# Second FFN matmul's last group, output normalisation and store, and the order of the Vector engine's setup and first modulation products

A Trainium2 kernel in raw Bass, reviewed for correctness before it was run.

## The reference

~~~python
import math
import jax, jax.numpy as jnp
from jax import lax
import numpy as np
D_MODEL = 2048
BATCH = 1
SEQ = 256
DEPTH = 1
CHUNK = 64
N_MIXERS = 3
HEAD_DIM = 64
ROPE_THETA = 10000.0
MAX_START_FRAME = 4096
RMS_EPS = 1e-6
SUBLN_EPS = 1e-5
MASK_VALUE = -1e30
SWA_WINDOW = 128
SWA_WINDOW_CHUNKS = SWA_WINDOW // CHUNK
SWA_Q_HEADS = D_MODEL // HEAD_DIM
SWA_KV_HEADS = 8
SWA_GROUP = SWA_Q_HEADS // SWA_KV_HEADS
DIFF_HEADS = D_MODEL // (2 * HEAD_DIM)
DIFF_Q_BLOCK = 128
RWKV_HEAD = 64
RWKV_HEADS = D_MODEL // RWKV_HEAD
RWKV_DECAY_LORA = 96
RWKV_AAA_LORA = 96
RWKV_GATE_LORA = 256
RWKV_LNX_EPS = 64e-5
FFN_HIDDEN = ((8 * D_MODEL // 3 + 255) // 256) * 256
N_SWA_LAYERS = (DEPTH + N_MIXERS - 1) // N_MIXERS
N_DIFF_LAYERS = (DEPTH + N_MIXERS - 2) // N_MIXERS
N_RWKV_LAYERS = DEPTH // N_MIXERS
kernel_name = "hybrid_swa_diff_rwkv7_adaln_sandwich"
def rms_norm(x, g, eps=RMS_EPS):
    xf = x.astype(jnp.float32)
    y = xf * lax.rsqrt(jnp.mean(xf * xf, axis=-1, keepdims=True) + eps)
    return (y * g.astype(jnp.float32)).astype(x.dtype)
def rope_tables(positions):
    inv_freq = 1.0 / (ROPE_THETA ** (jnp.arange(0, HEAD_DIM, 2, dtype=jnp.float32) / HEAD_DIM))
    ang = positions.astype(jnp.float32)[..., None] * inv_freq
    return jnp.cos(ang)[:, :, None, :], jnp.sin(ang)[:, :, None, :]
def apply_rope(x, cos, sin):
    x1, x2 = jnp.split(x.astype(jnp.float32), 2, axis=-1)
    return jnp.concatenate([x1 * cos - x2 * sin, x2 * cos + x1 * sin], axis=-1).astype(x.dtype)
def swa_sink_attention(h, w_qkv, w_o, sinks, cos, sin):
    B, T, _ = h.shape
    nc = T // CHUNK
    dq = SWA_Q_HEADS * HEAD_DIM
    dkv = SWA_KV_HEADS * HEAD_DIM
    qkv = h @ w_qkv
    q = qkv[..., :dq].reshape(B, T, SWA_Q_HEADS, HEAD_DIM)
    k = qkv[..., dq:dq + dkv].reshape(B, T, SWA_KV_HEADS, HEAD_DIM)
    v = qkv[..., dq + dkv:].reshape(B, T, SWA_KV_HEADS, HEAD_DIM)
    q = apply_rope(q, cos, sin) * (HEAD_DIM ** -0.5)
    k = apply_rope(k, cos, sin)
    qb = q.reshape(B, nc, CHUNK, SWA_KV_HEADS, SWA_GROUP, HEAD_DIM)
    kb = k.reshape(B, nc, CHUNK, SWA_KV_HEADS, HEAD_DIM)
    vb = v.reshape(B, nc, CHUNK, SWA_KV_HEADS, HEAD_DIM)
    def band(t):
        parts = [jnp.pad(t, ((0, 0), (j, 0), (0, 0), (0, 0), (0, 0)))[:, :nc]
                 for j in range(SWA_WINDOW_CHUNKS - 1, -1, -1)]
        return jnp.concatenate(parts, axis=2)
    k_band, v_band = band(kb), band(vb)
    s = jnp.einsum('bnqhgd,bnkhd->bnhgqk', qb, k_band, preferred_element_type=jnp.float32)
    slot_chunk = jnp.arange(SWA_WINDOW_CHUNKS * CHUNK) // CHUNK
    key_chunk = jnp.arange(nc)[:, None] - (SWA_WINDOW_CHUNKS - 1 - slot_chunk)[None, :]
    s = jnp.where((key_chunk >= 0)[None, :, None, None, None, :], s, MASK_VALUE)
    sink = sinks.astype(jnp.float32).reshape(SWA_KV_HEADS, SWA_GROUP)[None, None, :, :, None, None]
    sink = jnp.broadcast_to(sink, s.shape[:-1] + (1,))
    p = jax.nn.softmax(jnp.concatenate([s, sink], axis=-1), axis=-1)[..., :-1]
    o = jnp.einsum('bnhgqk,bnkhd->bnqhgd', p.astype(v_band.dtype), v_band)
    return o.reshape(B, T, dq) @ w_o
def diff_attention(h, w_qkv, w_o, lam, subln_g, cos, sin, layer_idx):
    B, T, _ = h.shape
    H = DIFF_HEADS
    q, k, v = jnp.split(h @ w_qkv, 3, axis=-1)
    q = apply_rope(q.reshape(B, T, 2 * H, HEAD_DIM), cos, sin) * (HEAD_DIM ** -0.5)
    k = apply_rope(k.reshape(B, T, 2 * H, HEAD_DIM), cos, sin)
    v = v.reshape(B, T, H, 2 * HEAD_DIM)
    lam_init = 0.8 - 0.6 * math.exp(-0.3 * layer_idx)
    lf = lam.astype(jnp.float32)
    lam_full = jnp.exp(jnp.sum(lf[0] * lf[1])) - jnp.exp(jnp.sum(lf[2] * lf[3])) + lam_init
    key_chunk = jnp.arange(T) // CHUNK
    nq = T // DIFF_Q_BLOCK
    q_blocks = jnp.moveaxis(q.reshape(B, nq, DIFF_Q_BLOCK, 2 * H, HEAD_DIM), 1, 0)
    def block(args):
        qb, blk = args
        s = jnp.einsum('bqhd,bkhd->bhqk', qb, k, preferred_element_type=jnp.float32)
        q_chunk = (blk * DIFF_Q_BLOCK + jnp.arange(DIFF_Q_BLOCK)) // CHUNK
        s = jnp.where(key_chunk[None, :] <= q_chunk[:, None], s, MASK_VALUE)
        p = jax.nn.softmax(s, axis=-1).reshape(B, H, 2, DIFF_Q_BLOCK, T)
        a = p[:, :, 0] - lam_full * p[:, :, 1]
        return jnp.einsum('bhqk,bkhe->bqhe', a.astype(v.dtype), v)
    o = lax.map(block, (q_blocks, jnp.arange(nq)))
    o = jnp.moveaxis(o, 0, 1).reshape(B, T, H, 2 * HEAD_DIM)
    o = rms_norm(o, subln_g, SUBLN_EPS) * (1.0 - lam_init)
    return o.reshape(B, T, H * 2 * HEAD_DIM) @ w_o
def rwkv7_time_mix(h, mu, w_rkv, w_o, w0, w1, w2, a0, a1, a2, g1, g2, k_k, k_a, r_k, lnx_g, lnx_b):
    B, T, D = h.shape
    H, N = RWKV_HEADS, RWKV_HEAD
    xx = jnp.pad(h, ((0, 0), (1, 0), (0, 0)))[:, :-1] - h
    xr, xw, xk, xv, xa, xg = [h + xx * mu[i] for i in range(6)]
    r = xr @ w_rkv[0]
    k = xk @ w_rkv[1]
    v = xv @ w_rkv[2]
    w = -jax.nn.softplus(-(w0 + jnp.tanh(xw @ w1) @ w2).astype(jnp.float32)) - 0.5
    decay = jnp.exp(-jnp.exp(w))
    a = jax.nn.sigmoid((a0 + (xa @ a1) @ a2).astype(jnp.float32))
    g = jax.nn.sigmoid(xg @ g1) @ g2
    kk = (k * k_k).astype(jnp.float32).reshape(B, T, H, N)
    kk = kk / jnp.maximum(jnp.linalg.norm(kk, axis=-1, keepdims=True), 1e-12)
    k = k.astype(jnp.float32) * (1.0 + (a - 1.0) * k_a.astype(jnp.float32))
    def heads(t):
        return t.astype(jnp.float32).reshape(B, T, H, N)
    rf, kf, vf = heads(r), heads(k), heads(v)
    def step(S, inp):
        r_t, w_t, k_t, v_t, kk_t, a_t = inp
        sa = jnp.einsum('bhij,bhj->bhi', S, -kk_t)
        S = (S * w_t[:, :, None, :] + sa[..., None] * (kk_t * a_t)[:, :, None, :]
             + v_t[..., None] * k_t[:, :, None, :])
        return S, jnp.einsum('bhij,bhj->bhi', S, r_t)
    tm = lambda t: jnp.moveaxis(t, 1, 0)
    S0 = jnp.zeros((B, H, N, N), jnp.float32)
    _, y = lax.scan(step, S0, (tm(rf), tm(heads(decay)), tm(kf), tm(vf), tm(kk), tm(heads(a))))
    y = jnp.moveaxis(y, 0, 1)
    mean = jnp.mean(y, axis=-1, keepdims=True)
    var = jnp.mean(jnp.square(y - mean), axis=-1, keepdims=True)
    yn = ((y - mean) * lax.rsqrt(var + RWKV_LNX_EPS)).reshape(B, T, D) * lnx_g + lnx_b
    bonus = (jnp.sum(rf * kf * r_k, axis=-1, keepdims=True) * vf).reshape(B, T, D)
    return ((yn + bonus).astype(h.dtype) * g) @ w_o
def swiglu(h, w_in, w_out):
    gate, up = jnp.split(h @ w_in, 2, axis=-1)
    return (jax.nn.silu(gate) * up) @ w_out
def setup_inputs(seed: int = 0) -> dict:
    key = jax.random.key(seed)
    keys = iter(jax.random.split(key, 40))
    f32 = jnp.float32
    D, F = D_MODEL, FFN_HIDDEN
    def nrm(shape, scale):
        return jax.random.normal(next(keys), shape, f32) * scale
    x = nrm((BATCH, SEQ, D), 1.0)
    c = nrm((BATCH, D), 1.0)
    start = jax.random.randint(next(keys), (BATCH, 1), 0, MAX_START_FRAME, dtype=jnp.int32)
    positions = start + jnp.arange(SEQ, dtype=jnp.int32)[None, :]
    na, nb, ncc = N_SWA_LAYERS, N_DIFF_LAYERS, N_RWKV_LAYERS
    swa_out = (SWA_Q_HEADS + 2 * SWA_KV_HEADS) * HEAD_DIM
    return {
        "x": x,
        "c": c,
        "positions": positions,
        "mod_w": nrm((DEPTH, D, 6 * D), 0.5 * D ** -0.5),
        "mod_b": nrm((DEPTH, 6 * D), 0.02),
        "norm_g": 1.0 + nrm((DEPTH, 4, D), 0.05),
        "ffn_w_in": nrm((DEPTH, D, 2 * F), D ** -0.5),
        "ffn_w_out": nrm((DEPTH, F, D), F ** -0.5),
        "swa_w_qkv": nrm((na, D, swa_out), D ** -0.5),
        "swa_w_o": nrm((na, SWA_Q_HEADS * HEAD_DIM, D), (SWA_Q_HEADS * HEAD_DIM) ** -0.5),
        "swa_sinks": nrm((na, SWA_Q_HEADS), 1.0),
        "diff_w_qkv": nrm((nb, D, 3 * D), D ** -0.5),
        "diff_w_o": nrm((nb, D, D), D ** -0.5),
        "diff_lambda": nrm((nb, 4, HEAD_DIM), 0.1),
        "diff_subln_g": 1.0 + nrm((nb, 2 * HEAD_DIM), 0.05),
        "rwkv_mu": jax.random.uniform(next(keys), (ncc, 6, D), f32),
        "rwkv_w_rkv": nrm((ncc, 3, D, D), D ** -0.5),
        "rwkv_w_o": nrm((ncc, D, D), D ** -0.5),
        "rwkv_w0": jax.random.uniform(next(keys), (ncc, D), f32, minval=-6.0, maxval=-1.0),
        "rwkv_w1": nrm((ncc, D, RWKV_DECAY_LORA), D ** -0.5),
        "rwkv_w2": nrm((ncc, RWKV_DECAY_LORA, D), 0.1 * RWKV_DECAY_LORA ** -0.5),
        "rwkv_a0": nrm((ncc, D), 0.1),
        "rwkv_a1": nrm((ncc, D, RWKV_AAA_LORA), D ** -0.5),
        "rwkv_a2": nrm((ncc, RWKV_AAA_LORA, D), 0.1 * RWKV_AAA_LORA ** -0.5),
        "rwkv_g1": nrm((ncc, D, RWKV_GATE_LORA), D ** -0.5),
        "rwkv_g2": nrm((ncc, RWKV_GATE_LORA, D), RWKV_GATE_LORA ** -0.5),
        "rwkv_k_k": 0.85 + nrm((ncc, D), 0.05),
        "rwkv_k_a": 1.0 + nrm((ncc, D), 0.05),
        "rwkv_r_k": nrm((ncc, RWKV_HEADS, RWKV_HEAD), 0.1),
        "rwkv_lnx_g": 1.0 + nrm((ncc, D), 0.05),
        "rwkv_lnx_b": nrm((ncc, D), 0.02),
    }
def reference(x, c, positions, mod_w, mod_b, norm_g, ffn_w_in, ffn_w_out,
              swa_w_qkv, swa_w_o, swa_sinks,
              diff_w_qkv, diff_w_o, diff_lambda, diff_subln_g,
              rwkv_mu, rwkv_w_rkv, rwkv_w_o, rwkv_w0, rwkv_w1, rwkv_w2,
              rwkv_a0, rwkv_a1, rwkv_a2, rwkv_g1, rwkv_g2,
              rwkv_k_k, rwkv_k_a, rwkv_r_k, rwkv_lnx_g, rwkv_lnx_b):
    cos, sin = rope_tables(positions)
    cond = jax.nn.silu(c)
    for i in range(DEPTH):
        mod = cond @ mod_w[i] + mod_b[i]
        sh_m, sc_m, gt_m, sh_f, sc_f, gt_f = jnp.split(mod[:, None, :], 6, axis=-1)
        h = rms_norm(x, norm_g[i, 0]) * (1.0 + sc_m) + sh_m
        kind, j = i % N_MIXERS, i // N_MIXERS
        if kind == 0:
            y = swa_sink_attention(h, swa_w_qkv[j], swa_w_o[j], swa_sinks[j], cos, sin)
        elif kind == 1:
            y = diff_attention(h, diff_w_qkv[j], diff_w_o[j], diff_lambda[j], diff_subln_g[j],
                               cos, sin, i)
        else:
            y = rwkv7_time_mix(h, rwkv_mu[j], rwkv_w_rkv[j], rwkv_w_o[j], rwkv_w0[j], rwkv_w1[j],
                               rwkv_w2[j], rwkv_a0[j], rwkv_a1[j], rwkv_a2[j], rwkv_g1[j],
                               rwkv_g2[j], rwkv_k_k[j], rwkv_k_a[j], rwkv_r_k[j],
                               rwkv_lnx_g[j], rwkv_lnx_b[j])
        x = x + gt_m * rms_norm(y, norm_g[i, 1])
        h = rms_norm(x, norm_g[i, 2]) * (1.0 + sc_f) + sh_f
        x = x + gt_f * rms_norm(swiglu(h, ffn_w_in[i], ffn_w_out[i]), norm_g[i, 3])
    return x
_drawn_inputs = setup_inputs
def setup_inputs(seed=0):
    import zlib
    import numpy as np
    out = dict(_drawn_inputs(seed))
    spreads = {}
    factors = {'swa_sinks': 8.0}
    for name, (base, spread) in spreads.items():
        noise = np.random.default_rng([zlib.crc32(name.encode()), seed]).standard_normal(out[name].shape)
        drawn = base * np.exp(spread * noise) if base else spread * noise
        out[name] = __import__('jax').numpy.asarray(drawn.astype(out[name].dtype))
    for name, factor in factors.items():
        out[name] = (out[name] * factor).astype(out[name].dtype)
    return out
~~~

## The kernel before

This version passed the check below.

Parts that the change does not touch are left out, as marked.

~~~python
from contextlib import ExitStack
import concourse.bass as bass
from concourse import mybir
P = 128
F32 = mybir.dt.float32
F32R = mybir.dt.float32r
I32 = mybir.dt.int32
ACT = mybir.ActivationFunctionType
ALU = mybir.AluOpType
AX = mybir.AxisListType
D = 2048
T = 256
HB = T // P
KT = D // P
N = 512
NB = D // N
HD = 64
HALF = HD // 2
CHUNK = 64
QH = D // HD
KVH = 8
KVW = KVH * HD
F = 5632
FB = F // N
FT = F // P
SCALE = float(HD) ** -0.5
RMS_EPS = 1e-6
MASKED = -1e30
WP = 4
WRING = 4
SRING = 2
MP = 2
MPN = KT // MP
MRING = 4
G_KV, G_Q0, G_ATT, G_WO, G_F1 = 0, 8, 12, 28, 40
G_F2 = G_F1 + 2 * WP * FB
SH_M, SC_M, GT_M, SH_F, SC_F, GT_F = (NB * n for n in range(6))
PI_IN = 3.1415925
TWO_PI = (6.28125, 0.0019350051879882812, 3.0199188e-07)
ROUND = 12582912.0
def after(q, s, n=1):
    return q + (s + n) // 4, (s + n) % 4
def build(nc, x, cT, pos, invf, mod_w, modbT, gT, w_qkv, w_o, sinks, w_in, w_out, out):
    with ExitStack() as ctx:
        def sb(name, shape, dt=F32):
            return ctx.enter_context(nc.sbuf_tensor(name, shape, dt))
        def sem(name):
            return ctx.enter_context(nc.semaphore(name))
# ... lines 49 to 79 left out
        ctx.enter_context(nc.sbuf_tensor("arena", [P, 80 * 256], F32))
# ... lines 81 to 98 left out
        rtmp = at("rtmp", 62, [P, HB, N])
        y = at("y", 32, [P, HB, D])
        x1 = at("x1", 48, [P, HB, D])
        grow = at("grow", 64, [P, D])
        diag1 = at("diag1", 72, [P, 8, P])
        junk = at("junk", 76, [P, N])
        hf = at("hf", 76, [P, 2, 4 * P])
        guT = at("guT", 0, [P, FT, T])
        diag3 = at("diag3", 44, [P, 8, P])
        sg = at("sg", 72, [P, HB, N])
        gu = at("gu", 76, [P, HB, N])
        ps = ctx.enter_context(nc.psum_tensor("ps", [P, 8, N], F32))
        w_loaded = [sem(f"w_loaded{s}") for s in range(WRING)]
        hi_done, lo_done, lop_done = sem("hi_done"), sem("lo_done"), sem("lop_done")
        pe_done = sem("pe_done")
        m_loaded = [sem(f"m_loaded{s}") for s in range(MRING)]
        acc_step = sem("acc_step")
        joined, reduced, mod_added = sem("joined"), sem("reduced"), sem("mod_added")
        c_in, k_in, x_in, x1_in = sem("c_in"), sem("k_in"), sem("x_in"), sem("x1_in")
        consts = sem("consts")
        id_zero, id_done = sem("id_zero"), sem("id_done")
        silu_c = sem("silu_c")
        setup = sem("setup")
        sines = sem("sines")
        tables = sem("tables")
# ... lines 124 to 130 left out
            sem(n) for n in ("sc_pe", "sc_read", "rmax", "m_ready", "es_sum", "es_done"))
        p_exp, den_sum, r_ready, p_act, p_pool = (
            sem(n) for n in ("p_exp", "den_sum", "r_ready", "p_act", "p_pool"))
        pt_pe, pt_act = sem("pt_pe"), sem("pt_act")
        pv_pe, oThi_done, oT_ready = sem("pv_pe"), sem("oThi_done"), sem("oT_ready")
        vc, diag_done, diag_pe, grow_done = sem("vc"), sem("diag_done"), sem("diag_pe"), sem("grow_done")
        ysq, ychain, yms, yrs, z_done = sem("ysq"), sem("ychain"), sem("yms"), sem("yrs"), sem("z_done")
        x1_done, x1sq, n2_act, n2_dve, n2_pe = (sem(n) for n in ("x1_done", "x1sq", "n2_act", "n2_dve", "n2_pe"))
        hf2, hhi2, h2_ready, h2p_ready, a2 = (sem(n) for n in ("hf2", "hhi2", "h2_ready", "h2p_ready", "a2"))
        f_half, silu_done, gu_done, gu_pe, guT_done = (
            sem(n) for n in ("f_half", "silu_done", "gu_done", "gu_pe", "guT_done"))
        gk_hi, gk_lo = sem("gk_hi"), sem("gk_lo")
        y2_half, y2sq, y2ms, y2rs, y2_step, stored = (
            sem(n) for n in ("y2_half", "y2sq", "y2ms", "y2rs", "y2_step", "stored"))
        MCOL0, MCOL, MCOL2 = 6, 5, 7
        block = ctx.enter_context(nc.Block())
        @block.sync
        def _(sp):
            def load_w(q, s, src, first=False):
                if not first:
                    for done in (hi_done, lo_done, lop_done):
                        sp.wait_ge(done, 4 * q + s - 3)
                sp.dma_start(raw[:, s], src).then_inc(w_loaded[s], 16)
            def load_m(n, j, col=None, first=False):
                if not first:
                    sp.wait_ge(acc_step, MP * (MPN * n + j - 3))
                c = n if col is None else col
                src = mod_w.rearrange("(j t p) n -> j p t n", p=P, t=MP)[j][:, :, bass.ds(c * N, N)]
                sp.dma_start(mraw[:, j % 4], src).then_inc(m_loaded[j % 4], 16)
            def block_src(w, r, col):
                return w.rearrange("(r t p) n -> r p t n", p=P, t=WP)[r][:, :, bass.ds(col, N)]
            sp.dma_start(ccol[:, :], cT).then_inc(c_in, 16)
            def load_first_w(g):
                load_w(g // 4, g % 4, block_src(w_qkv, g // 3, (D, D + KVW, 0)[g % 3]), first=g < 4)
# ... lines 165 to 180 left out
            load_w(3, 2, block_src(w_qkv, 2, N))
            def beside(i, w, cols, n, last=False):
                for k in range(16):
                    if k == 7:
# ... lines 185 to 204 left out
            load_w(10, 0, block_src(w_in, 0, 0))
            sp.wait_ge(oT_ready, 8)
            for b in range(HB):
                sp.dma_start(x1[:, b], x[b * P:(b + 1) * P, :]).then_inc(x1_in, 16)
            for s in range(1, 4):
                load_w(10, s, block_src(w_in, s, 0))
# ... lines 211 to 218 left out
            f1_ahead(0, False)
            with sp.Fori(1, 5) as i:
                f1_ahead(i, True)
            with sp.Fori(5, FB - 1) as i:
                f1_ahead(i, False)
            for s in range(4):
                load_w(11 + 2 * (FB - 1), s, block_src(w_in, s, F + (FB - 1) * N))
            with sp.Fori(0, FT // 4) as i:
                for s in range(4):
                    src = w_out.rearrange("(k s p) (a n) -> s p k a n", p=P, s=4, n=N)[s][:, bass.ds(i, 1)]
                    load_w(G_F2 // 4 + i, s, src)
            for b in range(HB):
                for e in range(2):
                    sp.wait_ge(y2_step, 6 * b + 4 + e + 1)
                    cs = slice(e * D // 2, (e + 1) * D // 2)
                    sp.dma_start(out[b * P:(b + 1) * P, cs], x1[:, b, cs]).then_inc(stored, 16)
            sp.wait_ge(stored, 16 * 2 * HB)
        @block.scalar
        def _(act):
            A = nc.scalar.activation
            def hi(q, s):
                act.wait_ge(w_loaded[s], 16 * (q + 1))
                if not (isinstance(q, int) and 4 * q + s < SRING):
                    act.wait_ge(pe_done, 4 * q + s - 1)
                A(whi[:, s % 2], raw[:, s], ACT.Copy).then_inc(hi_done, 1)
            for dst, src in ((posi, pos), (freq, invf), (gcol, gT), (mbias, modbT), (sinkp, sinks)):
                act.dma_start(dst[:], src).then_inc(k_in, 16)
            for b in range(HB):
                act.dma_start(x0[:, b], x[b * P:(b + 1) * P, :]).then_inc(x_in, 16)
            act.wait_ge(c_in, 16)
            A(ccol[:, :], ccol[:, :], ACT.Silu).then_inc(silu_c, 1)
            act.wait_ge(x_in, 32)
            for b in range(HB):
                A(nT[:, 8 * b:8 * b + 8].rearrange("p k t -> p (k t)"), x0[:, b], ACT.Square,
                  accum_out=ssq[:, b, 0:1]).then_inc(xsq, 1)
            for b in range(HB):
                act.wait_ge(xrs, b + 1)
                A(x0[:, b], x0[:, b], ACT.Copy, scale=rstd[:, b:b + 1]).then_inc(xn, 1)
            for b in range(HB):
                for r in range(4):
                    act.wait_ge(xt, 4 * b + r + 1)
                    A(nT[:, 4 * r:4 * r + 4, b * P:(b + 1) * P],
                      ps[:, 4 * b + r].rearrange("p (k t) -> p k t", t=P), ACT.Copy).then_inc(nT_done, 1)
            act.wait_ge(setup, 12)
            A(ropeC[:, :, 0:HALF], ropeC[:, :, 0:HALF], ACT.Sin).then_inc(sines, 1)
            A(ropeS[:, :, HALF:], ropeS[:, :, HALF:], ACT.Sin).then_inc(sines, 1)
            def half_ready(sig, count, q, b):
                if b == 0:
                    act.wait_ge(sig, count)
                else:
                    act.wait_ge(pe_done, 4 * q + 4)
            for c in range(4):
                act.wait_ge(hf_done, c + 1)
                A(hThi[:, 4 * c:4 * c + 4], nT[:, 4 * c:4 * c + 4], ACT.Copy).then_inc(hhi_done, 1)
                for g in range(3 * c, 3 * c + 3):
                    hi(g // 4, g % 4)
            for e, dst in enumerate((qs, vr, qs)):
                for b in range(HB):
                    act.wait_ge(half_done if b == 0 else pe_done, e + 1 if b == 0 else 10 + e)
                    if e == 2 and b == 0:
                        act.wait_ge(rope_c, 1)
                    A(dst[:, b], ps[:, 2 * e + b], ACT.Copy).then_inc(half_evac, 1)
                if e == 0:
                    hi(3, 0)
            def probs(i, u, between=None):
                act.wait_ge(m_ready, 2 * i + u + 1)
                for b in range(HB):
# ... lines 286 to 391 left out
            act.wait_ge(yrs, 4)
            A(y[:, 1, 0:D // 2], x1[:, 1, 0:D // 2], ACT.Copy, scale=rstd[:, 3:4]).then_inc(n2_act, 1)
            h2_hi(2, 3, 4, 5)
            hi(10, 2)
            h2_hi(6, 7)
            def f1(i, first, tail):
                q = 10 + 2 * i
                for u in range(2):
                    for s in range(4):
# ... lines 401 to 404 left out
                        if u == 0 and s == 1 and not first:
                            act.wait_ge(gu_pe, 2 * i - 1)
                            A(guT[:, bass.ds(4 * i - 4, 4), 0:P],
                              ps[:, 6].rearrange("p (k t) -> p k t", t=P), ACT.Copy).then_inc(guT_done, 1)
                        if u == 0 and s == 3:
                            if not first:
                                act.wait_ge(gu_done, 2 * i)
                            for b in range(HB):
                                half_ready(f_half, 2 * i + 1, q, b)
                                A(sg[:, b], ps[:, b], ACT.Silu).then_inc(silu_done, 1)
                        if tail and u == 1 and s in (0, 2):
                            grow_evac(s // 2, 4, 4)
            def gk(i, s):
                act.wait_ge(pe_done, G_F2 + 4 * i + s - 3)
                if isinstance(i, int) and i == 0 and s == 0:
                    act.wait_ge(guT_done, 2 * (FB - 1))
                A(hThi[:, s], guT[:, bass.ds(4 * i + s, 1)].rearrange("p k t -> p (k t)"),
                  ACT.Copy).then_inc(gk_hi, 1)
# ... lines 423 to 425 left out
            f1(FB - 1, False, True)
            act.wait_ge(gu_pe, 2 * FB - 1)
            A(guT[:, 4 * FB - 4:4 * FB, 0:P], ps[:, 6].rearrange("p (k t) -> p k t", t=P),
              ACT.Copy).then_inc(guT_done, 1)
            q2 = G_F2 // 4
            def f2(i, end=False):
                for s in range(4):
                    if s < 3:
                        gk(i, s + 1)
                        hi(*after(q2 + i, s))
                    elif not end:
                        gk(i + 1, 0)
                        hi(*after(q2 + i, s))
            f2(0)
            with act.Fori(1, FT // 4 - 1) as i:
                f2(i)
            act.wait_ge(guT_done, 2 * FB)
            f2(FT // 4 - 1, end=True)
            for b in range(HB):
                act.wait_ge(y2_half, b + 1)
                A(guT[:, 8 * b:8 * b + 8].rearrange("p k t -> p (k t)"),
                  ps[:, 4 * b:4 * b + 4].rearrange("p a n -> p (a n)"), ACT.Square,
                  accum_out=stat[:, 2 + b:3 + b]).then_inc(y2sq, 1)
        @block.vector
        def _(dve):
            V = nc.vector
            def lo(q, s):
                dve.wait_ge(hi_done, 4 * q + s + 1)
                V.tensor_tensor(wlo[:, s % 2, 0:2], raw[:, s, 0:2], whi[:, s % 2, 0:2].bitcast(F32),
                                ALU.subtract).then_inc(lo_done, 1)
            def mod(n, j, a, waits):
                dve.wait_ge(m_loaded[j % 4], 16 * (2 * n + j // 4 + 1))
                if j == 0 and waits is not None:
                    dve.wait_ge(reduced, waits)
                for t in range(MP):
# ... lines 461 to 469 left out
            def mod_add(n, bank=MCOL):
                dve.wait_ge(reduced, n + 1)
                V.tensor_tensor(modT[:, bass.ds(4 * n, 4)], ps[:, bank, 0:4], mbias[:, bass.ds(4 * n, 4)],
                                ALU.add).then_inc(mod_added, 1)
            count = [0]
            def link(ins):
                count[0] += 1
                ins.then_inc(setup, 1)
                dve.wait_ge(setup, count[0])
            V.memset(ones[:, :], 1.0)
            V.memset(mhalf[:, :], -0.5)
            V.memset(mask[0:CHUNK, 0:2 * CHUNK], 0.0)
            V.memset(mask[CHUNK:P, CHUNK:], 0.0)
            V.memset(mask[CHUNK:P, 0:CHUNK], MASKED)
            V.memset(mask[0:CHUNK, 2 * CHUNK:], MASKED).then_inc(consts, 1)
            dve.wait_ge(k_in, 80)
            link(V.tensor_copy(posf[:, :], posi[:, :]))
            link(V.tensor_tensor(ropeS[:, :, HALF:], posf[:, :].unsqueeze(2).broadcast_to([P, HB, HALF]),
                                 freq[:, :].unsqueeze(1).broadcast_to([P, HB, HALF]), ALU.mult))
            link(V.tensor_scalar(sinkn[:, :], sinkp[:, :], -1.0, None, ALU.mult))
            turns = ropeC[:, :, HALF:]
            ang, angc = ropeS[:, :, HALF:], ropeC[:, :, 0:HALF]
            link(V.tensor_scalar(angc, ang, 0.0, None, ALU.add))
            for r, shift in ((ang, 0.0), (angc, 0.25)):
                link(V.tensor_scalar(turns, r, 1.0 / (2.0 * 3.141592653589793), shift, ALU.mult, ALU.add))
                link(V.tensor_scalar(turns, turns, ROUND, -ROUND, ALU.add, ALU.add))
                for part in TWO_PI:
                    link(V.scalar_tensor_tensor(r, turns, -part, r, ALU.mult, ALU.add))
            link(V.tensor_scalar(angc, angc, 1.5707963267948966, PI_IN, ALU.add, ALU.min))
            link(V.tensor_scalar(angc, angc, -PI_IN, None, ALU.max))
            link(V.tensor_scalar(ang, ang, PI_IN, -PI_IN, ALU.min, ALU.max))
            assert count[0] == SETUP_ANGLES
            dve.wait_ge(xsq, 2)
            V.tensor_scalar(stat[:, 12:14], ssq[:, :, 0], 1.0 / D, RMS_EPS, ALU.mult, ALU.add).then_inc(xms, 1)
            dve.wait_ge(silu_c, 1)
            def first_mod(n, js):
                for j in js:
                    mod(n, j, n % 2, n - 1 if n >= 2 else None)
            def modulate(c):
                ks = slice(4 * c, 4 * c + 4)
                dve.wait_ge(reduced, 2 * c + 2)
                V.tensor_tensor(modT[:, 0:2 * KT].rearrange("p (s k) -> p s k", s=2)[:, :, ks],
                                ps[:, MCOL0, 0:8].rearrange("p (s k) -> p s k", s=2),
                                mbias[:, 0:2 * KT].rearrange("p (s k) -> p s k", s=2)[:, :, ks],
                                ALU.add).then_inc(mod_added, 2)
                dve.wait_ge(mod_added, 2 * c + 2)
                V.scalar_tensor_tensor(acol[:, ks], modT[:, KT + 4 * c:KT + 4 * c + 4], 1.0, gcol[:, 0, ks],
                                       ALU.add, ALU.mult).then_inc(a1, 1)
                dve.wait_ge(a1, c + 1)
                for k in range(4 * c, 4 * c + 4):
# ... lines 520 to 522 left out
            def h_lo(c):
                dve.wait_ge(hhi_done, c + 1)
                V.tensor_tensor(hTlo[:, 4 * c:4 * c + 4], nT[:, 4 * c:4 * c + 4],
                                hThi[:, 4 * c:4 * c + 4].bitcast(F32), ALU.subtract).then_inc(h_ready, 1)
            def rope_parts(n, half_count, dst):
                dve.wait_ge(half_evac, half_count)
                V.tensor_tensor(dst.rearrange("p b (h d) -> p b h d", d=HD),
                                qs[:].rearrange("p b (h d) -> p b h d", d=HD),
                                ropeC[:].unsqueeze(2).broadcast_to([P, HB, 8, HD]), ALU.mult).then_inc(rope_a, 1)
                yield
                dve.wait_ge(rope_a, n + 1)
                dve.wait_ge(rope_b, 2 * n + 2)
                V.tensor_tensor(dst, dst, rtmp[:], ALU.add).then_inc(rope_c, 1)
                yield
            for c in range(4):
                first_mod(2 * c, range(0, 4))
                if c == 0:
                    dve.wait_ge(sines, 2)
                    V.tensor_copy(ropeC[:, :, HALF:], ropeC[:, :, 0:HALF])
                    V.tensor_scalar(ropeS[:, :, 0:HALF], ropeS[:, :, HALF:], -1.0, None,
                                    ALU.mult).then_inc(tables, 1)
                    dve.wait_ge(nT_done, 8)
                else:
                    modulate(c - 1)
                first_mod(2 * c, range(4, 8))
                if c:
                    h_lo(c - 1)
                    for g in (3 * c - 3, 3 * c - 2):
                        lo(g // 4, g % 4)
                first_mod(2 * c + 1, range(0, 4))
                if c:
                    lo((3 * c - 1) // 4, (3 * c - 1) % 4)
                first_mod(2 * c + 1, range(4, 8))
            first_mod(8, range(0, 2))
            modulate(3)
            first_mod(8, range(2, 3))
            h_lo(3)
            lo(2, 1)
            lo(2, 2)
            dve.wait_ge(h_ready, 4)
            V.memset(s1[:, :, :, 0:CHUNK], 0.0).then_inc(zeros, 1)
            first_mod(8, range(3, 5))
            lo(2, 3)
            keys = rope_parts(0, 2, kr[:])
            next(keys)
            first_mod(8, range(5, 8))
            next(keys)
            lo(3, 0)
            def max_and_sinks(i):
                def second(u):
                    V.tensor_tensor(s1[:, u, :, CHUNK:].rearrange("p (e m) k -> p e m k", e=2),
                                    ps[:, 4 + 2 * u:6 + 2 * u, 0:6 * CHUNK].rearrange("p e (m k) -> p e m k", m=2),
                                    mask[:].unsqueeze(1).unsqueeze(1).broadcast_to([P, 2, 2, 3 * CHUNK]),
                                    ALU.add).then_inc(sc_read, 1)
                def first_half(u):
                    V.tensor_tensor(s0[:, u].rearrange("p (e m) k -> p e m k", e=2),
                                    ps[:, 2:4, u * 256:(u + 1) * 256].rearrange("p e (m k) -> p e m k", m=2),
                                    mask[:, CHUNK:].unsqueeze(1).unsqueeze(1).broadcast_to([P, 2, 2, P]),
                                    ALU.add).then_inc(sc_read, 1)
                dve.wait_ge(sc_pe, 2 * i + 1)
                second(0)
# ... lines 584 to 587 left out
                for u in range(2):
                    dve.wait_ge(sc_read, 4 * i + 2 * u + 2)
                    V.tensor_reduce(mx[:, u, 0], s0[:, u], AX.X, ALU.max).then_inc(rmax, 1)
                    V.tensor_reduce(mx[:, u, 1], s1[:, u, :, CHUNK:], AX.X, ALU.max).then_inc(rmax, 1)
                    dve.wait_ge(rmax, 4 * i + 2 * u + 2)
                    V.scalar_tensor_tensor(negm[:, u].rearrange("p b h -> p (b h)"),
# ... lines 594 to 597 left out
                    V.tensor_tensor(esink[:, u].rearrange("p b h -> p (b h)"),
                                    negm[:, u].rearrange("p b h -> p (b h)"),
                                    sinkp[:, bass.ds(16 * i + 8 * u, 8)], ALU.add).then_inc(es_sum, 1)
            def denominator(i, u):
                dve.wait_ge(p_exp, 2 * i + u + 1)
                dve.wait_ge(es_done, 2 * i + u + 1)
                V.tensor_tensor(den[:, u], den[:, u], esink[:, u], ALU.add).then_inc(den_sum, 1)
                dve.wait_ge(den_sum, 2 * i + u + 1)
                V.reciprocal(den[:, u], den[:, u]).then_inc(r_ready, 1)
# ... lines 607 to 750 left out
            def f1(i, first, with_mod, tail):
                q = 10 + 2 * i
                for u in range(2):
                    for s in range(4):
# ... lines 755 to 758 left out
                        if u == 0 and s == 1 and not first:
                            dve.wait_ge(gu_pe, 2 * i)
                            V.tensor_copy(guT[:, bass.ds(4 * i - 4, 4), P:2 * P],
                                          ps[:, 7].rearrange("p (k t) -> p k t", t=P)).then_inc(guT_done, 1)
                        if with_mod:
                            for j in F_MOD[4 * u + s]:
# ... lines 765 to 767 left out
                for b in range(HB):
                    if b == 0:
                        dve.wait_ge(f_half, 2 * i + 2)
                    else:
                        dve.wait_ge(pe_done, 4 * (q + 1) + 4)
                    dve.wait_ge(silu_done, 2 * i + b + 1)
                    V.tensor_tensor(gu[:, b], sg[:, b], ps[:, 2 + b], ALU.mult).then_inc(gu_done, 1)
            def gk_low(i, s):
                dve.wait_ge(gk_hi, 4 * i + s + 1)
                V.tensor_tensor(hTlo[:, s], guT[:, bass.ds(4 * i + s, 1)].rearrange("p k t -> p (k t)"),
                                hThi[:, s].bitcast(F32), ALU.subtract).then_inc(gk_lo, 1)
            f1(0, True, False, False)
            with dve.Fori(1, 5) as i:
# ... lines 781 to 786 left out
            f1(FB - 1, False, False, True)
            dve.wait_ge(gu_pe, 2 * FB)
            V.tensor_copy(guT[:, 4 * FB - 4:4 * FB, P:2 * P],
                          ps[:, 7].rearrange("p (k t) -> p k t", t=P)).then_inc(guT_done, 1)
            q2 = G_F2 // 4
            def f2(i, end=False):
                for s in range(4):
                    if s < 3:
                        gk_low(i, s + 1)
                        lo(*after(q2 + i, s))
                    elif not end:
                        gk_low(i + 1, 0)
                        lo(*after(q2 + i, s))
            f2(0)
            with dve.Fori(1, FT // 4 - 1) as i:
                f2(i)
            f2(FT // 4 - 1, end=True)
            for b in range(HB):
                dve.wait_ge(y2sq, b + 1)
                V.tensor_scalar(stat[:, 10 + b:11 + b], stat[:, 2 + b:3 + b], 1.0 / D, RMS_EPS, ALU.mult,
                                ALU.add).then_inc(y2ms, 1)
                dve.wait_ge(y2rs, b + 1)
                for e in range(4):
                    cs = slice(e * N, (e + 1) * N)
                    V.scalar_tensor_tensor(guT[:, 16 + 2 * e:18 + 2 * e].rearrange("p k t -> p (k t)"),
                                           ps[:, 4 * b + e], rstd[:, 4 + b:5 + b], grow[:, cs], ALU.mult,
                                           ALU.mult).then_inc(y2_step, 1)
                for e in range(2):
                    cs = slice(e * D // 2, (e + 1) * D // 2)
                    dve.wait_ge(y2_step, 6 * b + 2 * e + 2)
                    V.tensor_tensor(x1[:, b, cs], x1[:, b, cs],
                                    guT[:, 16 + 4 * e:20 + 4 * e].rearrange("p k t -> p (k t)"),
                                    ALU.add).then_inc(y2_step, 1)
        @block.gpsimd
        def _(pool):
            G = nc.gpsimd
            def lo(q, s):
                pool.wait_ge(hi_done, 4 * q + s + 1)
                G.tensor_tensor(wlo[:, s % 2, 2:4], raw[:, s, 2:4], whi[:, s % 2, 2:4].bitcast(F32),
                                ALU.subtract).then_inc(lop_done, 1)
            def inv_root(dst, src, done):
                G.tensor_tensor(dst, src, mhalf[:, :], ALU.pow).then_inc(done, 1)
            G.memset(ident[:, :], 0.0).then_inc(id_zero, 1)
            pool.wait_ge(id_zero, 1)
            G.affine_select(out=ident[:, :], in_=ident[:, :], compare_op=ALU.not_equal, fill=1.0, base=0,
                            pattern=[[-1, P]], channel_multiplier=1).then_inc(id_done, 1)
            pool.wait_ge(consts, 1)
            pool.wait_ge(xms, 1)
            for b in range(HB):
                inv_root(rstd[:, b:b + 1], stat[:, 12 + b:13 + b], xrs)
            def join(n, a):
                pool.wait_ge(acc_step, KT * (n + 1))
                G.tensor_tensor(acc[:, a, 0], acc[:, a, 0], acc[:, a, 1], ALU.add).then_inc(joined, 1)
            def rope(n, half_count):
                pool.wait_ge(half_evac, half_count)
                x4 = qs[:].rearrange("p b (h d) -> p b h d", d=HD)
                t4 = rtmp[:].rearrange("p b (h d) -> p b h d", d=HD)
# ... lines 844 to 847 left out
            for c in range(4):
# ... lines 849 to 854 left out
                join(2 * c + 1, 1)
            pool.wait_ge(tables, 1)
            for g in (9, 10, 11):
                lo(g // 4, g % 4)
# ... lines 859 to 861 left out
            def normalise(i, u):
                pool.wait_ge(r_ready, 2 * i + u + 1)
                G.tensor_tensor(s0[:, u], s0[:, u], den[:, u, 0].unsqueeze(2).broadcast_to([P, 4, P]),
                                ALU.mult).then_inc(p_pool, 1)
                if u == 0:
                    p = s1[:, u, :, CHUNK:]
                    G.tensor_tensor(p, p, den[:, u, 1].unsqueeze(2).broadcast_to([P, 4, 3 * CHUNK]),
                                    ALU.mult).then_inc(p_pool, 1)
            def attention(i, first, last):
                q = 3 + i
                rope(1 + i, 2 * (3 + i))
# ... lines 873 to 918 left out
            def h2_lo(n):
                b, r = H2_STEPS[n]
                pool.wait_ge(hhi2, n + 1)
                G.tensor_tensor(hTlo[:, 4 * r:4 * r + 4, b * P:(b + 1) * P],
                                hf[:, n % 2].rearrange("p (k t) -> p k t", t=P),
# ... lines 924 to 948 left out
            for s in range(4):
                lo(*after(10 + 2 * (FB - 1), s))
            pool.wait_ge(vc, 2)
            diagonals(diag3, 0)
            for s in range(2):
                lo(*after(11 + 2 * (FB - 1), s))
            pool.wait_ge(diag_pe, 6)
            diagonals(diag3, 1)
            for s in range(2, 4):
                lo(*after(11 + 2 * (FB - 1), s))
            q2 = G_F2 // 4
            with pool.Fori(0, FT // 4 - 1) as i:
                for s in range(4):
                    lo(*after(q2 + i, s))
            for s in range(3):
                lo(*after(q2 + FT // 4 - 1, s))
            for b in range(HB):
                pool.wait_ge(y2ms, b + 1)
                inv_root(rstd[:, 4 + b:5 + b], stat[:, 10 + b:11 + b], y2rs)
        @block.tensor
        def _(pe):
            mm = nc.tensor.matmul
            def split_ready(q, s):
                for done in (hi_done, lo_done, lop_done):
                    pe.wait_ge(done, 4 * q + s + 1)
            def three(dst, hi, lo, s, n, start, stop):
                mm(dst, hi, whi[:, s % 2, n], start=start, stop=False)
                mm(dst, hi, wlo[:, s % 2, n], start=False, stop=False)
                return mm(dst, lo, whi[:, s % 2, n], start=False, stop=stop)
            def project(q, s, hT, lT, bank, half_sig, bank_free=None, slot=None, halves=(0, 1)):
                r = s if slot is None else slot
                split_ready(q, r)
                for b in halves:
# ... lines 982 to 987 left out
                    if s == 3 and b == 0:
                        last.then_inc(half_sig, 1)
                if 1 in halves:
                    last.then_inc(pe_done, 1)
            def turn(dst, src):
                return nc.tensor.transpose(dst, src, ident[:, :])
            def reduce(n, a, bank=MCOL, col=0):
# ... lines 995 to 997 left out
                for f in range(4):
                    last = mm(ps[:, bank, col + f:col + f + 1], acc[:, a, 0, f * P:(f + 1) * P], ones[:, 0:1],
                              start=True, stop=True)
                last.then_inc(reduced, 1)
            pe.wait_ge(id_done, 1)
            pe.wait_ge(consts, 1)
            for b in range(HB):
                pe.wait_ge(xn, b + 1)
                for r in range(4):
                    for t in range(4):
                        last = turn(ps[:, 4 * b + r, t * P:(t + 1) * P], x0[:, b, (4 * r + t) * P:(4 * r + t + 1) * P])
                    last.then_inc(xt, 1)
            pe.wait_ge(nT_done, 8)
            for c in range(4):
                reduce(2 * c, 0, MCOL0)
# ... lines 1013 to 1128 left out
            def norm_turn(b):
                for r in range(4):
# ... lines 1131 to 1137 left out
                    if bank == 2:
                        pe.wait_ge(grow_done, 4)
                    if b == 1 and bank in H2_BANKS[0:4]:
                        pe.wait_ge(hf2, H2_STEPS.index((0, H2_BANKS.index(bank))) + 1)
                    if b == 0 and bank == MCOL:
                        pe.wait_ge(mod_added, 20)
                    for t in range(4):
                        k = 4 * r + t
                        last = turn(ps[:, bank, t * P:(t + 1) * P], y[:, b, k * P:(k + 1) * P])
                    last.then_inc(n2_pe, 1)
            norm_turn(0)
            def gu_turn(i):
                for b in range(HB):
                    pe.wait_ge(gu_done, 2 * (i - 1) + b + 1)
                    for t in range(4):
                        last = turn(ps[:, 6 + b, t * P:(t + 1) * P], gu[:, b, t * P:(t + 1) * P])
                    last.then_inc(gu_pe, 1)
            def f1(i, first, with_mod, tail):
                q = 10 + 2 * i
                if first:
                    for pair in ((0, 1), (2, 3)):
                        for b in range(HB):
                            if b == 1 and pair == (0, 1):
                                norm_turn(1)
                            for s in pair:
                                n = H2_STEPS.index((b, s))
                                pe.wait_ge(h2p_ready if n % 2 else h2_ready, n // 2 + 1)
                                project(q, s, hThi, hTlo, 0, f_half, halves=(b,))
                else:
# ... lines 1167 to 1170 left out
                for s in range(4):
# ... lines 1172 to 1175 left out
                        spread(diag3, 0, 4, 4)
                    if tail and s == 2:
                        pe.wait_ge(grow_done, 6)
                        spread(diag3, 1, 4, 4)
            f1(0, True, False, False)
            with pe.Fori(1, 5) as i:
                f1(i, False, True, False)
            with pe.Fori(5, FB - 1) as i:
                f1(i, False, False, False)
            f1(FB - 1, False, False, True)
            gu_turn(FB)
            def f2(i, first, end):
                for s in range(4):
                    pe.wait_ge(gk_hi, 4 * i + s + 1)
                    pe.wait_ge(gk_lo, 4 * i + s + 1)
                    split_ready(G_F2 // 4 + i, s)
                    for b in range(HB):
                        tok = slice(b * P, (b + 1) * P)
                        for n in range(NB):
                            if first and s == 0 and b == 0 and n == 0:
                                pe.wait_ge(silu_done, 2 * FB)
                            if first and s == 0 and b == 0 and n == 2:
                                pe.wait_ge(gu_done, 2 * FB)
                            if first and s == 0 and b == 1 and n == 0:
                                pe.wait_ge(grow_done, 8)
                            if first and s == 0 and b == 1 and n == 2:
                                pe.wait_ge(guT_done, 2 * FB)
                            last = three(ps[:, 4 * b + n], hThi[:, s, tok], hTlo[:, s, tok], s, n,
                                         first and s == 0, end and s == 3)
                        if end and s == 3:
                            last.then_inc(y2_half, 1)
                    if not (end and s == 3):
                        last.then_inc(pe_done, 1)
            f2(0, True, False)
            with pe.Fori(1, FT // 4 - 1) as i:
                f2(i, False, False)
            f2(FT // 4 - 1, False, True)
SETUP_ANGLES = 17
F_MOD = [(0, 1), (2,), (3,), (4, 5), (6,), (7,), (), ()]
H2_STEPS = [(0, 0), (0, 1), (1, 0), (1, 1), (0, 2), (0, 3), (1, 2), (1, 3)]
H2_BANKS = [4, 5, 6, 7, 2, 3, 4, 5]
def kernel(**inputs):
    import numpy as np
    import concourse.bacc as bacc
    from concourse import mybir as mb
# ... lines 1221 to 1245 left out
    for name, a in arrays.items():
        feed[f"in_{name}"] = a
        args.append(nc.dram_tensor(f"in_{name}", a.shape, mb.dt.from_np(a.dtype), kind="ExternalInput").ap())
    args.append(nc.dram_tensor("out_0", (T, D), mb.dt.float32, kind="ExternalOutput").ap())
# ... lines 1250 to 1253 left out
~~~

## The change

The end of the kernel is to overlap better. The last four hidden blocks are reordered so that token half 0 finishes in PSUM first, the squares are taken bank by bank as each bank completes, and the residual adds are split between Vector and GpSimd with one store per 512-column slice. At the start, the Vector engine works on the first modulation block while it would otherwise wait for positions and for the squares of x. The rope-table finish and the wait for the transposed activations move to where they are needed.

~~~diff
--- before.py
+++ after.py
@@ -107,8 +107,11 @@
         diag3 = at("diag3", 44, [P, 8, P])
         sg = at("sg", 72, [P, HB, N])
         gu = at("gu", 76, [P, HB, N])
         ps = ctx.enter_context(nc.psum_tensor("ps", [P, 8, N], F32))
+        def gated(b, e):
+            k = 16 + 2 * (NB * b + e)
+            return guT[:, k:k + 2].rearrange("p k t -> p (k t)")
         w_loaded = [sem(f"w_loaded{s}") for s in range(WRING)]
         hi_done, lo_done, lop_done = sem("hi_done"), sem("lo_done"), sem("lop_done")
         pe_done = sem("pe_done")
         m_loaded = [sem(f"m_loaded{s}") for s in range(MRING)]
@@ -139,10 +142,10 @@
         hf2, hhi2, h2_ready, h2p_ready, a2 = (sem(n) for n in ("hf2", "hhi2", "h2_ready", "h2p_ready", "a2"))
         f_half, silu_done, gu_done, gu_pe, guT_done = (
             sem(n) for n in ("f_half", "silu_done", "gu_done", "gu_pe", "guT_done"))
         gk_hi, gk_lo = sem("gk_hi"), sem("gk_lo")
-        y2_half, y2sq, y2ms, y2rs, y2_step, stored = (
-            sem(n) for n in ("y2_half", "y2sq", "y2ms", "y2rs", "y2_step", "stored"))
+        y2_bank, y2sq, y2sum, y2ms, y2rs, y2_step, y2_pool, stored = (
+            sem(n) for n in ("y2_bank", "y2sq", "y2sum", "y2ms", "y2rs", "y2_step", "y2_pool", "stored"))
         MCOL0, MCOL, MCOL2 = 6, 5, 7
         block = ctx.enter_context(nc.Block())
         @block.sync
         def _(sp):
@@ -227,13 +230,16 @@
                 for s in range(4):
                     src = w_out.rearrange("(k s p) (a n) -> s p k a n", p=P, s=4, n=N)[s][:, bass.ds(i, 1)]
                     load_w(G_F2 // 4 + i, s, src)
             for b in range(HB):
-                for e in range(2):
-                    sp.wait_ge(y2_step, 6 * b + 4 + e + 1)
-                    cs = slice(e * D // 2, (e + 1) * D // 2)
+                for e in range(NB):
+                    if e < 2:
+                        sp.wait_ge(y2_pool, 2 * b + e + 1)
+                    else:
+                        sp.wait_ge(y2_step, 6 * b + 3 + e)
+                    cs = slice(e * N, (e + 1) * N)
                     sp.dma_start(out[b * P:(b + 1) * P, cs], x1[:, b, cs]).then_inc(stored, 16)
-            sp.wait_ge(stored, 16 * 2 * HB)
+            sp.wait_ge(stored, 16 * NB * HB)
         @block.scalar
         def _(act):
             A = nc.scalar.activation
             def hi(q, s):
@@ -440,13 +446,12 @@
             with act.Fori(1, FT // 4 - 1) as i:
                 f2(i)
             act.wait_ge(guT_done, 2 * FB)
             f2(FT // 4 - 1, end=True)
-            for b in range(HB):
-                act.wait_ge(y2_half, b + 1)
-                A(guT[:, 8 * b:8 * b + 8].rearrange("p k t -> p (k t)"),
-                  ps[:, 4 * b:4 * b + 4].rearrange("p a n -> p (a n)"), ACT.Square,
-                  accum_out=stat[:, 2 + b:3 + b]).then_inc(y2sq, 1)
+            for n in range(HB * NB):
+                act.wait_ge(y2_bank, n + 1)
+                A(guT[:, 2 * n:2 * n + 2].rearrange("p k t -> p (k t)"), ps[:, n], ACT.Square,
+                  accum_out=ssq[:, n // NB, n % NB:n % NB + 1]).then_inc(y2sq, 1)
         @block.vector
         def _(dve):
             V = nc.vector
             def lo(q, s):
@@ -481,8 +486,13 @@
             V.memset(mask[0:CHUNK, 0:2 * CHUNK], 0.0)
             V.memset(mask[CHUNK:P, CHUNK:], 0.0)
             V.memset(mask[CHUNK:P, 0:CHUNK], MASKED)
             V.memset(mask[0:CHUNK, 2 * CHUNK:], MASKED).then_inc(consts, 1)
+            def first_mod(n, js):
+                for j in js:
+                    mod(n, j, n % 2, n - 1 if n >= 2 else None)
+            dve.wait_ge(silu_c, 1)
+            first_mod(0, range(0, 4))
             dve.wait_ge(k_in, 80)
             link(V.tensor_copy(posf[:, :], posi[:, :]))
             link(V.tensor_tensor(ropeS[:, :, HALF:], posf[:, :].unsqueeze(2).broadcast_to([P, HB, HALF]),
                                  freq[:, :].unsqueeze(1).broadcast_to([P, HB, HALF]), ALU.mult))
@@ -498,14 +508,11 @@
             link(V.tensor_scalar(angc, angc, 1.5707963267948966, PI_IN, ALU.add, ALU.min))
             link(V.tensor_scalar(angc, angc, -PI_IN, None, ALU.max))
             link(V.tensor_scalar(ang, ang, PI_IN, -PI_IN, ALU.min, ALU.max))
             assert count[0] == SETUP_ANGLES
+            first_mod(0, range(4, 8))
             dve.wait_ge(xsq, 2)
             V.tensor_scalar(stat[:, 12:14], ssq[:, :, 0], 1.0 / D, RMS_EPS, ALU.mult, ALU.add).then_inc(xms, 1)
-            dve.wait_ge(silu_c, 1)
-            def first_mod(n, js):
-                for j in js:
-                    mod(n, j, n % 2, n - 1 if n >= 2 else None)
             def modulate(c):
                 ks = slice(4 * c, 4 * c + 4)
                 dve.wait_ge(reduced, 2 * c + 2)
                 V.tensor_tensor(modT[:, 0:2 * KT].rearrange("p (s k) -> p s k", s=2)[:, :, ks],
@@ -534,26 +541,27 @@
                 dve.wait_ge(rope_b, 2 * n + 2)
                 V.tensor_tensor(dst, dst, rtmp[:], ALU.add).then_inc(rope_c, 1)
                 yield
             for c in range(4):
-                first_mod(2 * c, range(0, 4))
-                if c == 0:
-                    dve.wait_ge(sines, 2)
-                    V.tensor_copy(ropeC[:, :, HALF:], ropeC[:, :, 0:HALF])
-                    V.tensor_scalar(ropeS[:, :, 0:HALF], ropeS[:, :, HALF:], -1.0, None,
-                                    ALU.mult).then_inc(tables, 1)
-                    dve.wait_ge(nT_done, 8)
-                else:
+                if c:
+                    first_mod(2 * c, range(0, 4))
+                    if c == 1:
+                        dve.wait_ge(nT_done, 8)
                     modulate(c - 1)
-                first_mod(2 * c, range(4, 8))
+                    first_mod(2 * c, range(4, 8))
                 if c:
                     h_lo(c - 1)
                     for g in (3 * c - 3, 3 * c - 2):
                         lo(g // 4, g % 4)
                 first_mod(2 * c + 1, range(0, 4))
                 if c:
                     lo((3 * c - 1) // 4, (3 * c - 1) % 4)
                 first_mod(2 * c + 1, range(4, 8))
+                if c == 0:
+                    dve.wait_ge(sines, 2)
+                    V.tensor_copy(ropeC[:, :, HALF:], ropeC[:, :, 0:HALF])
+                    V.tensor_scalar(ropeS[:, :, 0:HALF], ropeS[:, :, HALF:], -1.0, None,
+                                    ALU.mult).then_inc(tables, 1)
             first_mod(8, range(0, 2))
             modulate(3)
             first_mod(8, range(2, 3))
             h_lo(3)
@@ -801,23 +809,21 @@
             with dve.Fori(1, FT // 4 - 1) as i:
                 f2(i)
             f2(FT // 4 - 1, end=True)
             for b in range(HB):
-                dve.wait_ge(y2sq, b + 1)
+                dve.wait_ge(y2sq, NB * (b + 1))
+                V.tensor_reduce(stat[:, 2 + b:3 + b], ssq[:, b], AX.X, ALU.add).then_inc(y2sum, 1)
+                dve.wait_ge(y2sum, b + 1)
                 V.tensor_scalar(stat[:, 10 + b:11 + b], stat[:, 2 + b:3 + b], 1.0 / D, RMS_EPS, ALU.mult,
                                 ALU.add).then_inc(y2ms, 1)
                 dve.wait_ge(y2rs, b + 1)
-                for e in range(4):
+                for e in range(NB):
+                    V.scalar_tensor_tensor(gated(b, e), ps[:, NB * b + e], rstd[:, 4 + b:5 + b],
+                                           grow[:, e * N:(e + 1) * N], ALU.mult, ALU.mult).then_inc(y2_step, 1)
+                for e in (2, 3):
                     cs = slice(e * N, (e + 1) * N)
-                    V.scalar_tensor_tensor(guT[:, 16 + 2 * e:18 + 2 * e].rearrange("p k t -> p (k t)"),
-                                           ps[:, 4 * b + e], rstd[:, 4 + b:5 + b], grow[:, cs], ALU.mult,
-                                           ALU.mult).then_inc(y2_step, 1)
-                for e in range(2):
-                    cs = slice(e * D // 2, (e + 1) * D // 2)
-                    dve.wait_ge(y2_step, 6 * b + 2 * e + 2)
-                    V.tensor_tensor(x1[:, b, cs], x1[:, b, cs],
-                                    guT[:, 16 + 4 * e:20 + 4 * e].rearrange("p k t -> p (k t)"),
-                                    ALU.add).then_inc(y2_step, 1)
+                    dve.wait_ge(y2_step, 6 * b + e + 1)
+                    V.tensor_tensor(x1[:, b, cs], x1[:, b, cs], gated(b, e), ALU.add).then_inc(y2_step, 1)
         @block.gpsimd
         def _(pool):
             G = nc.gpsimd
             def lo(q, s):
@@ -964,8 +970,12 @@
                 lo(*after(q2 + FT // 4 - 1, s))
             for b in range(HB):
                 pool.wait_ge(y2ms, b + 1)
                 inv_root(rstd[:, 4 + b:5 + b], stat[:, 10 + b:11 + b], y2rs)
+                for e in range(2):
+                    cs = slice(e * N, (e + 1) * N)
+                    pool.wait_ge(y2_step, 6 * b + e + 1)
+                    G.tensor_tensor(x1[:, b, cs], x1[:, b, cs], gated(b, e), ALU.add).then_inc(y2_pool, 1)
         @block.tensor
         def _(pe):
             mm = nc.tensor.matmul
             def split_ready(q, s):
@@ -1184,29 +1194,39 @@
                 f1(i, False, False, False)
             f1(FB - 1, False, False, True)
             gu_turn(FB)
             def f2(i, first, end):
-                for s in range(4):
+                def hidden_ready(s):
                     pe.wait_ge(gk_hi, 4 * i + s + 1)
                     pe.wait_ge(gk_lo, 4 * i + s + 1)
                     split_ready(G_F2 // 4 + i, s)
+                def part(s, b):
+                    tok = slice(b * P, (b + 1) * P)
+                    for n in range(NB):
+                        if first and s == 0 and b == 0 and n == 0:
+                            pe.wait_ge(silu_done, 2 * FB)
+                        if first and s == 0 and b == 0 and n == 2:
+                            pe.wait_ge(gu_done, 2 * FB)
+                        if first and s == 0 and b == 1 and n == 0:
+                            pe.wait_ge(grow_done, 8)
+                        if first and s == 0 and b == 1 and n == 2:
+                            pe.wait_ge(guT_done, 2 * FB)
+                        last = three(ps[:, 4 * b + n], hThi[:, s, tok], hTlo[:, s, tok], s, n,
+                                     first and s == 0, end and s == 3)
+                        if end and s == 3:
+                            last.then_inc(y2_bank, 1)
+                    return last
+                for s in range(2 if end else 4):
+                    hidden_ready(s)
                     for b in range(HB):
-                        tok = slice(b * P, (b + 1) * P)
-                        for n in range(NB):
-                            if first and s == 0 and b == 0 and n == 0:
-                                pe.wait_ge(silu_done, 2 * FB)
-                            if first and s == 0 and b == 0 and n == 2:
-                                pe.wait_ge(gu_done, 2 * FB)
-                            if first and s == 0 and b == 1 and n == 0:
-                                pe.wait_ge(grow_done, 8)
-                            if first and s == 0 and b == 1 and n == 2:
-                                pe.wait_ge(guT_done, 2 * FB)
-                            last = three(ps[:, 4 * b + n], hThi[:, s, tok], hTlo[:, s, tok], s, n,
-                                         first and s == 0, end and s == 3)
-                        if end and s == 3:
-                            last.then_inc(y2_half, 1)
-                    if not (end and s == 3):
-                        last.then_inc(pe_done, 1)
+                        last = part(s, b)
+                    last.then_inc(pe_done, 1)
+                if end:
+                    for s in (2, 3):
+                        hidden_ready(s)
+                        part(s, 0)
+                    for s in (2, 3):
+                        part(s, 1)
             f2(0, True, False)
             with pe.Fori(1, FT // 4 - 1) as i:
                 f2(i, False, False)
             f2(FT // 4 - 1, False, True)
~~~

## The check

The check is the build for the chip, then a run in the instruction-level simulator with its race detector on. The run must end, and the outputs must be finite and agree with the reference within bounds. The ways it can end:

A. it passes
B. a data race: two accesses to the same memory (SBUF, PSUM or DRAM) that nothing orders, a PSUM bank conflict among them
C. a semaphore race: a wait that different increments can meet, or an increment or clear that is not ordered with a wait and can change what the wait sees
D. deadlock or hang: instructions wait on each other for ever, whether the build finds the cycle, the simulator stops, or the run times out
E. NaN or inf turns up in an output or on the way
F. wrong values: finite, but they differ from the reference by more than the check allows
G. a read of memory that was never written or still holds another tile's data, or an access out of bounds
H. the build refuses the kernel: no space, an operand or instruction that the hardware rules do not allow, or a check of the builder such as low-precision accumulation
I. the chip stops the program with an error

## The review, before the run

**Reordered last `f2`.** Slots `s` = 0 and 1 each increment `pe_done`; slot 2 no longer does.
- With `4*q` = 168, the largest remaining wait is `hi(q, 3)` on `4*q + s - 1` = 170. That value is reached after slot 1, so nothing waits for the dropped increment.
- `gk(10, 3)` needs only 168.
- `part(2, 1)` runs after `hidden_ready(3)`. It reads `whi`/`wlo` slot 0 and `hThi[:, 2]`, and no later `hi`, `lo` or `gk` overwrites them. Slot 3 uses ring slot 1, freed by slot 1's `pe_done`.
- Each bank still accumulates s = 0, 1, 2, 3, and `start` is true only for `first and s == 0`.

**`y2_bank`.** There are four increments from `part(3, 0)` (banks 0–3) and four from `part(3, 1)` (banks 4–7). They match `act.wait_ge(y2_bank, n + 1)` with `ps[:, n]`.
- PE never returns to a bank it has signalled.
- DVE reads banks `NB*b..NB*b+3` only after `y2sq >= 4(b+1)`, when ACT has left them. While DVE works on banks 0–3, PE and ACT are in 4–7.

**`guT` reuse.** The squares go to tiles 0–15 and `gated(b, e)` to 16–31, separately for each `b`. The last readers of `guT` are `gk` and `gk_low`. PE waits for both at count 44 before `part(3, 0)`, so every write follows `y2_bank`.

**Statistics.** ACT writes `ssq[:, n // NB, n % NB]`, and DVE reduces `ssq[:, b]` after all four. The result is right only if the last dimension is exactly four. The declaration is not shown, but the strided `ssq[:, :, 0]` and the 512-wide `junk` tile suggest per-bank sums already live there. The reduce-to-scale dependency is closed by `y2sum`, and scale-to-root by `y2ms` and `y2rs`.

**`y2_step`.** DVE alone increments it, six times per `b`: four products, then two adds.
- GpSimd waits for 6b+1 and 6b+2, which are products 0 and 1.
- DVE waits for 6b+3 and 6b+4, which are products 2 and 3.
- SP waits for `6*b + 3 + e`, that is 6b+5 and 6b+6, which are the two adds.
- `y2_pool` rises by two per `b`, and SP waits for 2b+1 and 2b+2.
- Eight stores give 128 = `16 * NB * HB`.
- GpSimd's adds for `b` = 0 delay `inv_root` for `b` = 1 but need nothing later from DVE, so no cycle forms. The `x1` slices are disjoint.

**Setup order.** `first_mod(0, range(0, 4))` needs `silu_c` and the first four `m_loaded`, neither of which depends on DVE. Products 4–7 need reloads gated at `acc_step` 2, 4, 6 and 8, which the first four supply.
- The new risk is that `xms` now follows all eight products. A hidden SP wait on `xn` or `nT_done` ahead of those loads would deadlock. The visible `load_m` and `load_w` waits are only `acc_step` and the split semaphores, and those splits already came after all of block 0.
- `act.wait_ge(setup, 12)` is short of the 17 setup steps. ACT has already waited for `xrs`, which comes from `xms`, still issued after step 17, so the sines remain ordered.

**Moved waits.** `nT_done` now stands before `modulate(0)`, the first DVE use of `nT` that is visible. `tables` comes after block 1's products. GpSimd waits for it before splitting group 9, and the key projection needs group 9, so DVE's own rope reads stay ordered. `mbias` is first read in `modulate`, after `k_in`.

**Shapes and numerics.** The tail's squares, products, adds and stores all work on [128, 512] fp32 slices. Four partial sums of squares change rounding only slightly. GpSimd touches SBUF only, so the skill's PSUM page, which bars it from PSUM, is respected.

The least trusted places are the hidden extent of `ssq` and the hidden SP load order at the start.

A 87%, B 4%, C 1%, D 3%, E 0.5%, F 2%, G 1%, H 1%, I 0.5%.

Forecast: A

## The result

The version passed the check.

## Which parts matter

Each of these was run through the same check:

- the change without its part at lines 805 to 819 (from `dve.wait_ge(y2sq, b + 1)`) of the kernel before: read memory that it had not written, or went out of bounds ("RuntimeError: Attempt to read data for sbuf tensor stat (id: 27) accessed memory that's uninitialized")

## Why

The result settles that the whole version ran to its end with correct values and no reported race. One run with a part left out shows one place where the change is coupled. The rest below is read from the code.

**Statistics.** ACT now squares one bank at a time and accumulates into `ssq[:, n // NB, n % NB:n % NB + 1]`. It no longer writes `stat[:, 2 + b:3 + b]`. DVE must therefore build that column itself, with `V.tensor_reduce(stat[:, 2 + b:3 + b], ssq[:, b], AX.X, ALU.add)` after `dve.wait_ge(y2sq, NB * (b + 1))`.

The run that kept the old DVE tail stopped on a read of uninitialised `stat`. That tail scaled `stat[:, 2 + b:3 + b]`, which nothing in the new tail wrote. The run does not test the wait count by itself. Keeping `b + 1` together with the new reduce would let DVE sum before all four banks were squared (not run).

**The dropped `pe_done` increments.** In the last `f2`, i = 10 and the weight group is 42. Before it, `pe_done` stands at 168; slots 0 and 1 raise it to 170. ACT's last split, `hi(42, 3)`, waits for `4 * q + s - 1` = 170, so slots 2 and 3 owe nothing.

Had the deferral begun at slot 1, the count would have stopped at 169. ACT would stand at `hi(42, 3)` in its trip s = 2. PE would stand at `hidden_ready(3)`, waiting for the `hi_done` of that same split. Both would wait for ever (not run).

**Late reads.** `part(2, 1)` reads ring slot 0 and `hThi[:, 2]` after `part(3, 0)`. Nothing later splits weights or hidden blocks, so both still hold their data. Each bank keeps the order 0, 1, 2, 3, and `stop` falls on slot 3.

**PSUM banks.** PE signals bank n by `last.then_inc(y2_bank, 1)` and does not return to it. ACT waits for n + 1. DVE enters banks 4b to 4b+3 at `y2sq` 4(b+1), when ACT has left them. While DVE works on banks 0–3, PE and ACT work only in banks 4–7.

**`guT` reuse.** Squares go to tiles 0–15 and `gated(b, e)` to tiles 16–31, of 44. PE passes `gk_hi` and `gk_lo` at 44 before `part(3, 0)`, so no hidden block is still to be read when the first `y2_bank` arrives. The old product tiles were shared between the two `b`. With GpSimd now reading two of them, separate tiles leave no reuse to order.

**Tail counts.** DVE raises `y2_step` six times per `b`: products at 6b+1 to 6b+4, adds at 6b+5 and 6b+6. GpSimd waits for 6b+1 and 6b+2, and SP for `6 * b + 3 + e` with e = 2, 3. The old store formula `6 * b + 4 + e + 1` with e = 3 and b = 1 would ask for 14 when only 12 ever come, and hang (not run). Eight stores of 16 give the final 128.

**Start.** `first_mod(0, range(0, 4))` needs `silu_c`, which ACT sends before it waits for `x_in`. The loads for products 4–7 need `acc_step` 2, 4, 6 and 8, all supplied by the first four products. `xms` is issued after setup step 17, and ACT's sines lie behind `xrs`, so `act.wait_ge(setup, 12)` is not the only order there.

**Not settled.** The extent of `ssq` and part of SP's start-up order are in lines left out; only the pass speaks for them. No run shows whether the change is faster.

## On a chip

The pass says nothing about speed: the skill's page on SBUF says a Vector instruction with two SBUF inputs and a GpSimd instruction that reads SBUF can block each other, and the residual adds are now split between those two engines. PSUM access in the tail is kept apart by increments attached to the producing instructions, which the skill's PSUM page requires; that rests on the code and that page. Nothing shown is a run on a chip.

## The review in hindsight

The forecast was right. The decisive steps were the two counts: `hi(q, 3)` on 170 against a `pe_done` that reaches 170 after slot 1, and the six `y2_step` increments set against every waiter in DVE, GpSimd and SP.

The review also paired ACT's new `ssq` columns with DVE's reduce under "Statistics". The run with the DVE part left out confirms that this pairing is essential: without the reduce, `stat` is read unwritten. The extent of `ssq` was properly left as an open point, since its declaration is not printed, and only the pass speaks for it. The setup order was worked through to the producers as far as the printed lines show them, including the short `setup, 12` wait, rather than trusted.

One thin place: the review noted separate `gated` tiles per `b` but did not say what sharing them, as the old code did, would have left to order once GpSimd became a reader.

## What to carry to other kernels

When a statistic moves to a new buffer or is cut into partial results, follow its old location to every reader; here a reader left on the old column met memory that nothing had written. When increments are dropped from a last trip, compute the largest wait still to come and check that the remaining increments reach it. Guard each PSUM bank between engines, for example by an increment on the instruction that last touches it or on a later compute instruction of the same engine, and let each further engine into the same bank and quadrant only after the previous one has signalled.
